# A change to a kernel

A Trainium2 kernel in Tile. Each change is traced through the code before it is run; then its result is given, and at the end why.

## The inputs

From the reference program:

~~~python
D_MODEL = 1024
BATCH = 1
SEQ = 128
DEPTH = 2
DEC_BATCH = 1
DEC_SEQ = 1024
PAST_LEN = 128
GRID_W = 64
HEAD_DIM = 64
NA_WIDTH = D_MODEL // 4
NA_HEADS = NA_WIDTH // HEAD_DIM
NA_WIN_R = 8
NA_WIN_C = 16
MLA_WIDTH = D_MODEL // 2
MLA_V = 64
MLA_HEADS = MLA_WIDTH // MLA_V
MLA_NOPE = 64
MLA_ROPE = 32
MLA_Q_RANK = 3 * D_MODEL // 8
MLA_KV_RANK = D_MODEL // 4
SGU_WIDTH = D_MODEL // 4
SGU_GROUPS = 4
SGU_CHUNK = 128
D_FF = 11 * D_MODEL // 4
CONV_W = 3
ROPE_THETA = 10000.0
EPS = 1e-6
Q_BLOCK = 128
NEG_INF = -1e30
NA_SCALE = HEAD_DIM ** -0.5
MLA_SCALE = (MLA_NOPE + MLA_ROPE) ** -0.5
PROJ_SIZES = (NA_WIDTH, NA_WIDTH, NA_WIDTH, MLA_Q_RANK, MLA_KV_RANK, MLA_ROPE, 2 * SGU_WIDTH)
IN_WIDTH = sum(PROJ_SIZES)
kernel_name = 'hybrid_na_mla_sgu_diffusion_step'
~~~

The reference program's inputs, by name, type and shape:

~~~text
x_prompt: float32 [1, 128, 1024]
x_sample: float32 [1, 1024, 1024]
cache_na_k: float32 [1, 2, 128, 4, 64]
cache_na_v: float32 [1, 2, 128, 4, 64]
cache_mla_ckv: float32 [1, 2, 128, 256]
cache_mla_krope: float32 [1, 2, 128, 32]
c: float32 [1, 1024]
c_ctx: float32 [1024]
w_mod: float32 [2, 1024, 6144]
b_mod: float32 [2, 6144]
g_mix: float32 [2, 1024]
w_in: float32 [2, 1024, 1952]
na_rpb: float32 [2, 4, 15, 31]
g_cq: float32 [2, 384]
w_uq: float32 [2, 384, 768]
g_ckv: float32 [2, 256]
w_ukv: float32 [2, 256, 1024]
g_sgu: float32 [2, 256]
w_sgu: float32 [2, 4, 128, 128]
b_sgu: float32 [2, 4, 128]
w_out: float32 [2, 1024, 1024]
g_ffn: float32 [2, 1024]
w_ffn_in: float32 [2, 1024, 5632]
ffn_conv_w: float32 [2, 3, 5632]
ffn_conv_b: float32 [2, 5632]
w_ffn_out: float32 [2, 2816, 1024]
g_final: float32 [1024]
~~~

## The kernel

This version passes the check below. Parts that the changes do not touch are left out, as marked.

~~~python
from contextlib import ExitStack
import numpy as np
import concourse.bass as bass
import concourse.tile as tile
from concourse import mybir
from concourse._compat import with_exitstack
F32 = mybir.dt.float32
F32R = mybir.dt.float32r
I32 = mybir.dt.int32
BF16 = mybir.dt.bfloat16
AF = mybir.ActivationFunctionType
ALU = mybir.AluOpType
AX = mybir.AxisListType
PSUM = bass.MemoryType.PSUM
DRAM = bass.MemoryType.DRAM
L = 2
D = 1024
T = 1152
G = 384
EPS = 1e-6
NEG = -1e30
NA_SCALE = 0.125
MLA_SCALE = float(np.float32(96.0) ** np.float32(-0.5))
FF = 22
CHUNKS = [2, 2, 3, 3, 3, 3, 3, 3]
LAST = len(CHUNKS) - 1
AHEAD = 1
SH_ACT, LO_DVE = (0, 2, 4, 6), (3,)
CP_NA, CP_MLA = "AVA", "AAAAA"
C_I, C_P, C_CM, C_IM, C_ON = 0, 128, 256, 320, 330
NCST = 334
NS = 3
V_GM, V_GF, V_GCQ, V_GCKV, V_CB, V_CW, V_BM, V_GFIN = 0, 8, 16, 19, 21, 65, 197, 245
NVEC = 253
def wtiles(c):
    n = 8 * CHUNKS[c]
    per = 8 if c == LAST else {2: 8, 3: 6}[CHUNKS[c]]
    return per, n // per
def _sched():
    starts = np.cumsum([0] + CHUNKS).tolist()
    out = [("in", i) for i in range(CHUNKS[0])]
    for c in range(1, len(CHUNKS)):
        n = CHUNKS[c] if c == LAST else 1
        out += [("in", starts[c] + i) for i in range(n)]
        out.append(("out", c - 1, starts[c - 1]))
        out += [("in", starts[c] + i) for i in range(n, CHUNKS[c])]
    out.append(("out", LAST, starts[-2]))
    return out
SCHED = _sched()
class WeightStream:
    def __init__(self, K, entries):
        self.K = K
        self.e = entries
        self.i = 0
        self.loaded = []
        self.split = {}
    def _load(self, j):
        while len(self.loaded) <= j and len(self.loaded) < len(self.e):
            ap, n, kind = self.e[len(self.loaded)]
            raw = self.K.wr.tile([128, 1024], F32, tag="wraw", name="wraw")
            self.K.nc.sync.dma_start(out=raw[:, 0:n], in_=ap)
            self.loaded.append(raw)
    def _split(self, j):
        if j in self.split or j >= len(self.e) or self.e[j][2] == "raw":
            return
        self._load(j)
        n = self.e[j][1]
        if self.e[j][2] == "hl":
            t = self.K.wh.tile([128, 2, 1024], F32R, tag="whl", name="whl")
            hl = (t[:, 0, 0:n], t[:, 1, 0:n])
        else:
            hl = (self.K.slot("wsh", F32R)[:, 0:n], self.K.slot("wsl", F32R)[:, 0:n])
        self.K.hilo(hl[0], hl[1], self.loaded[j][:, 0:n], pool=True)
        self.split[j] = hl
    def next(self):
        j = self.i
        self.i += 1
        self._load(j + 1)
        self._split(j)
        if self.e[j][2] == "hl":
            self._split(j + 1)
        self._load(j + 2)
        raw = self.loaded[j]
        self.loaded[j] = None
        return self.split.pop(j, None), raw
class Feat:
    def __init__(self, K):
        self.K = K
        self.s = {}
    def _unit(self, g, k, p):
        u = (g * 8 + k) * 2 + p
        if u // 3 not in self.s:
            self.s[u // 3] = self.K.slot("h", F32R)
        return self.s[u // 3][:, (u % 3) * G:(u % 3 + 1) * G]
    def h(self, k, g):
        return self._unit(g, k, 0)
    def l(self, k, g):
        return self._unit(g, k, 1)
class Wide:
    def __init__(self, hh, hl):
        self.hh, self.hl = hh, hl
    def h(self, k, g):
        return self.hh[k][:, g * G:(g + 1) * G]
    def l(self, k, g):
        return self.hl[k][:, g * G:(g + 1) * G]
class Kern:
    def __init__(self, ctx, tc, io):
        self.ctx, self.tc, self.nc, self.io = ctx, tc, tc.nc, io
        P = lambda name, bufs, **kw: ctx.enter_context(tc.tile_pool(name=name, bufs=bufs, **kw))
# ... lines 110 to 114 left out
        self.ptp = P("pt", 2)
        self.tmp_p = P("tmp", 3)
        self.sq_p = P("sq", 2)
        self.st_p = P("st", 6)
# ... lines 119 to 122 left out
    def slot(self, name, dt=F32):
        return self.sp.tile([128, T], dt, tag="s", name=name)
    def tmp(self, name="tmp", dt=F32):
        return self.tmp_p.tile([128, 512], dt, tag="tmp", name=name)
    def sqt(self):
        return self.sq_p.tile([128, G], F32, tag="sq", name="sq")
    def st(self, name):
        return self.st_p.tile([128, 32], F32, tag="st", name=name)
    def hilo(self, hi, lo, src, pool=False):
        self.nc.scalar.copy(hi, src)
        e = self.nc.gpsimd if pool else self.nc.vector
        e.tensor_tensor(out=lo, in0=src, in1=hi.bitcast(F32), op=ALU.subtract)
    def mm3(self, ps, wh, wl, xh, xl, n, order=None):
        order = order or list(range(n))
        mm = self.nc.tensor.matmul
        last = len(order) - 1
        for i, k in enumerate(order):
            mm(ps, wh(k), xh(k), start=(i == 0), stop=False)
            mm(ps, wh(k), xl(k), start=False, stop=False)
            mm(ps, wl(k), xh(k), start=False, stop=(i == last))
    def constants(self):
        nc, io = self.nc, self.io
        c = self.cp.tile([128, NCST], F32, name="cst")
        nc.sync.dma_start(out=c, in_=io["cst"])
        self.I = c[:, C_I:C_I + 128]
# ... lines 148 to 152 left out
        self.vec = [self.cp.tile([128, NVEC], F32, name=f"vec{l}") for l in range(L)]
        self.mod = [self.cp.tile([128, 48, 2], F32, name=f"mod{l}") for l in range(L)]
        self.mpart = self.cp.tile([128, 48, 2], F32, name="mpart")
        self.a1 = [self.cp.tile([128, 8, 2], F32, name=f"a1_{l}") for l in range(L)]
        self.a2 = [self.cp.tile([128, 8, 2], F32, name=f"a2_{l}") for l in range(L)]
        self.junk = self.cp.tile([128, 1024], BF16, name="junk")
        self.krtok = self.cp.tile([128, 9, 32], F32, name="krtok")
    def constants2(self):
        for l in range(L):
            self.nc.scalar.dma_start(out=self.vec[l], in_=self.io["vecs"][l])
    def load_cond(self):
        nc, cc = self.nc, self.io["cc"]
        self.sc = []
        for i in range(2):
            t = self.ptp.tile([128, 1024], F32, tag="pt", name="sc")
            nc.scalar.dma_start(out=t, in_=bass.AP(tensor=cc.tensor, offset=cc[i].offset, ap=[[0, 128], [1, 1024]]))
            nc.scalar.activation(out=t, in_=t, func=AF.Silu)
            self.sc.append(t)
    def mod_tile(self, l, t, conds=(0, 1), raw=None):
        nc = self.nc
        if raw is None:
            raw = self.wm.tile([128, 1024], F32, tag="wm", name="wm")
            nc.sync.dma_start(out=raw, in_=self.io["wmodT"][l, t])
        for c in conds:
            i = nc.vector.scalar_tensor_tensor(
                out=self.junk[:, 0:1024], in0=raw, scalar=1.0, in1=self.sc[c], op0=ALU.mult, op1=ALU.mult,
                accum_out=self.mpart[:, t, c:c + 1])
        return i
    def mod_finish(self, l, c0, c1, conds=(0, 1)):
        nc = self.nc
        s = slice(8 * c0, 8 * c1)
        for c in conds:
            nc.vector.tensor_tensor(out=self.mod[l][:, s, c], in0=self.mpart[:, s, c],
                                    in1=self.vec[l][:, V_BM + 8 * c0:V_BM + 8 * c1], op=ALU.add)
            for chunk, a, gcol in ((1, self.a1[l], V_GM), (4, self.a2[l], V_GF)):
                if c0 <= chunk < c1:
                    nc.vector.scalar_tensor_tensor(
                        out=a[:, :, c], in0=self.mod[l][:, 8 * chunk:8 * chunk + 8, c], scalar=1.0,
                        in1=self.vec[l][:, gcol:gcol + 8], op0=ALU.add, op1=ALU.mult)
    def m(self, l, chunk, k, cond):
        return self.mod[l][:, 8 * chunk + k, cond:cond + 1]
    @staticmethod
    def segs(g):
        return [(0, 128, 1), (128, 384, 0)] if g == 0 else [(g * G, (g + 1) * G, 0)]
    def rsqrt(self, ps, n):
        nc = self.nc
        v, y, t = self.st("rv")[:, 0:n], self.st("ry")[:, 0:n], self.st("rt")[:, 0:n]
        nc.vector.tensor_scalar(out=v, in0=ps, scalar1=EPS, scalar2=None, op0=ALU.add)
        nc.vector.tensor_scalar(out=y.bitcast(I32), in0=v.bitcast(I32), scalar1=1, scalar2=None,
                                op0=ALU.logical_shift_right)
        nc.vector.tensor_scalar(out=y.bitcast(I32), in0=y.bitcast(I32), scalar1=-1.0,
                                scalar2=float(0x5F3759DF), op0=ALU.mult, op1=ALU.add)
        for _ in range(3):
            nc.vector.tensor_tensor(out=t, in0=y, in1=y, op=ALU.mult)
            nc.vector.scalar_tensor_tensor(out=t, in0=t, scalar=-0.5, in1=v, op0=ALU.mult, op1=ALU.mult)
            self.last_rs = nc.vector.scalar_tensor_tensor(out=y, in0=t, scalar=1.5, in1=y, op0=ALU.add, op1=ALU.mult)
        return y
    def sq_begin(self, late=None):
        self.sumsq, self.late, self.srcs = self.slot("sumsq"), late, {}
        self.sqx = self.slot("sqx") if late is not None else None
    def sq_add(self, k, x, g, eng=None):
        nc = self.nc
        cs = slice(g * G, (g + 1) * G)
        sq = lambda o: nc.scalar.activation(out=o, in_=x[:, cs], func=AF.Square)
        direct = (5, 6, 7) if g == self.late else ()
        if k == 0:
# ... lines 219 to 224 left out
        else:
            t = self.sqt()
            sq(t)
            (eng or nc.gpsimd).tensor_tensor(out=self.srcs[g][0], in0=self.srcs[g][0], in1=t, op=ALU.add)
    def stats(self, srcs, onecol, ps):
        for j in range(3):
            for i, s in enumerate(srcs):
                self.nc.tensor.matmul(ps[:, j:j + 1], s[:, j * 128:(j + 1) * 128], self.ones[:, onecol:onecol + 1],
                                      start=(i == 0), stop=(i == len(srcs) - 1))
    def bcast(self, ps, y):
        for i in range(3):
            self.nc.tensor.matmul(ps[:, i * 128:(i + 1) * 128], y[:, i:i + 1].to_broadcast([128, 128]),
                                  self.I, start=True, stop=True)
    def rstd(self, srcs, onecol, bank):
        self.stats(srcs, onecol, bank[:, 384:387])
        y = self.rsqrt(bank[:, 384:387], 3)
        self.bcast(bank, y)
        return bank[:, 0:G]
    def sbank(self, name):
        return self.pS.tile([128, 512], F32, tag="S", name=name)
    def bank(self, name):
        return self.pT.tile([128, 512], F32, tag="T", name=name)
    def obank(self, name):
        return self.pO.tile([128, 512], F32, tag="O", name=name)
    def anybank(self, name):
        self.nb += 1
        return self.sbank(name) if self.nb % 2 else self.bank(name)
    def norm_group(self, x, l, a, shc, g, f, R=None):
        nc = self.nc
        R = self.rstd(self.srcs.pop(g), 0, self.obank("R")) if R is None else R
        for k in range(8):
            t = self.tmp("nt")
            for c0, c1, cond in self.segs(g):
                o = slice(c0 - g * G, c1 - g * G)
                i = nc.vector.scalar_tensor_tensor(out=t[:, o], in0=x[k][:, c0:c1], scalar=a[:, k, cond:cond + 1],
                                                   in1=R[:, o], op0=ALU.mult, op1=ALU.mult)
                sh = self.m(l, shc, k, cond)
                if k in SH_ACT:
                    nc.scalar.activation(out=t[:, o], in_=t[:, o], func=AF.Identity, bias=sh)
                else:
                    i = nc.vector.tensor_scalar(out=t[:, o], in0=t[:, o], scalar1=sh, scalar2=None, op0=ALU.add)
            self.hilo(f.h(k, g), f.l(k, g), t[:, 0:G], pool=k not in LO_DVE)
        self.last_norm = i
    def wx(self, ps, W, f, g, n=8, w=128, w0=0, order=None):
        self.mm3(ps, lambda k: W[0][:, w0 + k * w:w0 + (k + 1) * w], lambda k: W[1][:, w0 + k * w:w0 + (k + 1) * w],
                 lambda k: f.h(k, g), lambda k: f.l(k, g), n, order)
    def xw(self, ps, f, t, W, w, n=8):
        o = slice((t % 3) * 128, (t % 3 + 1) * 128)
        self.mm3(ps, lambda k: f.h(k, t // 3)[:, o], lambda k: f.l(k, t // 3)[:, o],
                 lambda k: W[0](k), lambda k: W[1](k), n)
    def proj(self, W, f, n=8, w=128, order=(0, 1, 2)):
        for g in order:
            ps = self.bank("pj")[:, 0:G]
            self.wx(ps, W, f, g, n, w)
            yield g, slice(g * G, (g + 1) * G), ps
    def tok_weights(self, kper, w):
        his, los = [], []
        for k0 in range(0, 8, kper):
            n = (min(8, k0 + kper) - k0) * w
            _, raw = self.W.next()
            hi, lo = self.slot("twh", F32R), self.slot("twl", F32R)
            self.hilo(hi[:, 0:n], lo[:, 0:n], raw[:, 0:n], pool=True)
            his.append(hi)
            los.append(lo)
        f = lambda a: lambda k: a[k // kper][:, (k % kper) * w:(k % kper + 1) * w]
        return f(his), f(los)
    def mixer(self, l, box):
        f, norm = box.pop()
        odram = self.dp.tile([4, 128, T], F32, name=f"odram{l}")
        mix = self.sgu(l, f, odram, (1, 2, 0) if l == 0 else (0, 1, 2), norm)
        norm = None
        cq, ckv, sums = self.latents(l, f)
        mix()
        mix = None
        self.lat_norm(l, cq, ckv, sums)
        sums = None
        mla = self.mla(l, cq, ckv)
        cq = ckv = None
        self.na(l, f, odram, mla)
        ob = mla["go"]()
        mla = None
        return self.out_proj(l, ob, odram)
    def sgu(self, l, f, odram, order, norm):
# ... lines 308 to 311 left out
        for h in range(2):
            nc.scalar.dma_start(
                out=misc[64 * h:64 * h + 64, 512:768].rearrange("p (a b) -> p a b", b=128),
                in_=bass.AP(tensor=bs.tensor, offset=bs[l, h].offset, ap=[[0, 64], [256, 2], [1, 128]]))
        gs = io["gsgu"]
        nc.scalar.dma_start(out=misc[:, 768:1024],
                            in_=bass.AP(tensor=gs.tensor, offset=gs[l].offset, ap=[[0, 128], [1, 256]]))
        nc.scalar.dma_start(out=tabk[:, 0:512], in_=io["tabk"])
        u = [self.slot("u") for _ in range(2)]
        Ws = [self.W.next()[0] for _ in range(2)]
        for j, g in enumerate(order):
            if norm:
                norm(g)
            if j == 2:
                W = self.tok_weights(3, 320)
# ... lines 327 to 331 left out
        if l == 0:
            with self.tc.issue_after(self.last_norm.ins):
                self.mod_some(0, 2)
        vg = [self.slot("vg") for _ in range(3)]
        ss = self.st("ss")
        for i in range(9):
            t = order[i // 3] * 3 + i % 3
            ps = self.bank("pv")
            self.xw(ps[:, 0:320], f, t, W, 320)
            va = vg[t // 3][:, (t % 3) * 256:(t % 3) * 256 + 256]
            nc.scalar.activation(out=va, in_=ps[:, 0:256], func=AF.Gelu_apprx_tanh)
            sq = self.tmp("vsq")
            nc.scalar.activation(out=sq[:, 0:256], in_=va, func=AF.Square, accum_out=ss[:, t:t + 1])
            if t == 0:
                nc.vector.tensor_copy(self.krtok[:, 0, :], ps[:, 256:288])
                nc.gpsimd.dma_start(out=io["nkr"][l], in_=self.krtok[:, 0, :])
            else:
                r = self.tmp("kr")
                nc.vector.tensor_tensor(out=r[:, 0:64], in0=ps[:, 256:320], in1=tabk[:, (t - 1) * 64:t * 64],
                                        op=ALU.mult)
                nc.gpsimd.tensor_tensor(out=self.krtok[:, t, :], in0=r[:, 0:32], in1=r[:, 32:64], op=ALU.add)
            if l == 0:
                self.mod_some(0, 2)
        sm = self.st("sm")
        nc.vector.tensor_scalar(out=sm[:, 0:9], in0=ss[:, 0:9], scalar1=1.0 / 256, scalar2=None, op0=ALU.mult)
        y = self.rsqrt(sm[:, 0:9], 9)
        def mix():
            oc = [self.slot("oc") for _ in range(2)]
            vt = lambda t: vg[t // 3][:, (t % 3) * 256:(t % 3) * 256 + 256]
            for t in range(9):
                nc.vector.scalar_tensor_tensor(out=vt(t), in0=vt(t), scalar=y[:, t:t + 1], in1=misc[:, 768:1024],
                                               op0=ALU.mult, op1=ALU.mult)
            for t0 in range(0, 9, 3):
                for gp in range(2):
                    ps = self.bank("mx")
                    for t in range(t0, t0 + 3):
                        for h in range(2):
                            c = gp * 128 + h * 64
                            nc.tensor.matmul(ps[64 * h:64 * h + 64, (t - t0) * 128:(t - t0) * 128 + 128], vt(t)[:, c:c + 64],
                                             misc[:, 2 * c:2 * c + 128], start=True, stop=True)
                    mt = self.tmp("mt")
                    b = misc[:, 512 + gp * 128:512 + gp * 128 + 128].unsqueeze(1).to_broadcast([128, 3, 128])
                    r3 = lambda a: a[:, 0:G].rearrange("p (t x) -> p t x", x=128)
                    nc.vector.tensor_tensor(out=r3(mt), in0=r3(ps), in1=b, op=ALU.add)
                    cs = slice(t0 * 128, (t0 + 3) * 128)
                    nc.gpsimd.tensor_tensor(out=oc[gp][:, cs], in0=mt[:, 0:G], in1=u[gp][:, cs], op=ALU.mult)
            for gp in range(2):
                nc.sync.dma_start(out=odram[2 + gp], in_=oc[gp])
        return mix
    def latents(self, l, f):
        nc = self.nc
        raws, sums = [], []
        for n in (3, 2):
            s = self.slot("ssum")
            for i in range(n):
                W, _ = self.W.next()
                r = self.slot("lat")
                for g, cs, ps in self.proj(W, f):
                    nc.vector.tensor_copy(r[:, cs], ps)
                    if i == 0:
                        nc.scalar.activation(out=s[:, cs], in_=r[:, cs], func=AF.Square)
                    else:
                        t = self.tmp("lsq")
                        nc.scalar.activation(out=t[:, 0:G], in_=r[:, cs], func=AF.Square)
                        nc.gpsimd.tensor_tensor(out=s[:, cs], in0=s[:, cs], in1=t[:, 0:G], op=ALU.add)
                raws.append(r)
                if l == 0:
                    self.mod_some(0, 3)
            sums.append(s)
        return raws[:3], raws[3:], sums
    def lat_norm(self, l, cq, ckv, sums):
        nc, vec = self.nc, self.vec[l]
        for g in range(3):
            cs = slice(g * G, (g + 1) * G)
            for raws, onecol, gcol, bank in ((ckv, 2, V_GCKV, self.obank), (cq, 1, V_GCQ, self.sbank)):
                R = self.rstd([sums[onecol - 1][:, cs]], onecol, bank("R"))
                for k, r in enumerate(raws):
                    nc.vector.scalar_tensor_tensor(out=r[:, cs], in0=r[:, cs], scalar=vec[:, gcol + k:gcol + k + 1],
                                                   in1=R, op0=ALU.mult, op1=ALU.mult)
        for k in range(2):
            nc.sync.dma_start(out=self.io["nckv"][l, k], in_=ckv[k][:, 0:128])
    def emit_T(self, u, i):
        nc = self.nc
        blocks = u["tb"][i]
        n = len(blocks) * 128
        Tt = self.bank("T")
        for b, (s, pc) in enumerate(blocks):
            nc.tensor.transpose(Tt[:, b * 128:(b + 1) * 128], u["P"][s][:, pc:pc + 128], self.I)
        if i % 2 == 0:
            u["pt"] = self.ptp.tile([128, 1024], F32, tag="pt", name="PT")
        PT = u["pt"][:, (i % 2) * 512:(i % 2) * 512 + n]
        (nc.scalar.copy if u["cp"][i] == "A" else nc.vector.tensor_copy)(PT, Tt[:, 0:n])
        u["PT"][i] = PT
    def emit_PV(self, u, i):
        nc = self.nc
        if i == 0:
            u["O"] = self.obank("O")
            u["nop"] = [0, 0]
        PT = u["PT"].pop(i)
        for w, c0, n, o0, grp in u["pv"][i]:
            u["nop"][grp] += 1
            nc.tensor.matmul(u["O"][64 * grp:64 * grp + 64, o0:o0 + n], w, PT[:, c0:c0 + n],
                             start=(u["nop"][grp] == 1), stop=(u["nop"][grp] == u["tot"][grp]))
    def emit_fin(self, u):
        nc = self.nc
        O = u["O"]
        r = self.st("rr")
        nc.vector.reciprocal(r[:, 0:2], u["sm"][:, 0:2])
        for s in range(2):
            nc.tensor.matmul(O[64 * s:64 * s + 64, 256:384], r[:, s:s + 1].to_broadcast([128, 64]), self.I,
                             start=True, stop=True)
        c = self.tmp("cb")
        nc.scalar.copy(c[0:64, 0:256], O[64:128, 0:256])
        nc.vector.tensor_tensor(out=c[0:64, 0:256], in0=O[0:64, 0:256], in1=c[0:64, 0:256], op=ALU.add)
# ... lines 446 to 450 left out
        if "dma" in u:
            nc.sync.dma_start(out=u["dma"], in_=d)
    def run_units(self, units):
        prev = None
        for u in units + [None]:
            nb = len(prev["tb"]) if prev else 0
            done_t = done_pv = 0
            def step(upto):
                nonlocal done_t, done_pv
                while done_pv < upto:
                    while done_t < min(done_pv + 4, nb):
                        self.emit_T(prev, done_t)
                        done_t += 1
                    self.emit_PV(prev, done_pv)
                    done_pv += 1
            if u:
                u["tot"] = [0, 0]
                for b in u["pv"]:
                    for *_, grp in b:
                        u["tot"][grp] += 1
                u["S"](u, 0)
            step(nb // 2)
            if u:
                u["S"](u, 1)
            step(nb)
            if prev:
                self.emit_fin(prev)
                for fn in prev.get("after", ()):
                    fn()
            prev = u
    def na(self, l, f, odram, mla):
        nc, io = self.nc, self.io
        units = []
        raw = {}
        for nm in ("q", "k"):
            for i in range(2):
                W, _ = self.W.next()
                r = raw[nm, i] = self.slot(nm + "raw")
                for g, cs, ps in self.proj(W, f):
                    if nm == "k":
                        nc.vector.tensor_copy(r[:, cs], ps)
                    else:
                        nc.scalar.mul(r[:, cs], ps, -NA_SCALE)
                if nm == "k":
                    nc.sync.dma_start(out=io["nk"][l, i], in_=r[:, 0:128])
        r = None
        kso = self.slot("kso", F32R)
        ksv = kso[:, 0:512].rearrange("p (h x) -> p h x", x=128)
        st = {}
        def head(h):
            i, hh = h // 2, h % 2
            ck = self.tmp("ck")
            nc.scalar.dma_start(out=ck[:, 0:128], in_=io["cak"][l, i])
            rows = slice(64 * hh, 64 * hh + 64)
            QH, QL, KS = self.slot("QH", F32R), self.slot("QL", F32R), self.slot("KS", F32R)
            q, k = raw["q", i][rows, :], raw["k", i][rows, :]
            if hh:
                raw["q", i] = raw["k", i] = None
            for o in (0, 64):
                nc.scalar.copy(QH[o:o + 64, :], q)
            for o in (0, 64):
                e = nc.gpsimd if o else nc.vector
                e.tensor_tensor(out=QL[o:o + 64, :], in0=q, in1=QH[64 * hh:64 * hh + 64, :].bitcast(F32),
                                op=ALU.subtract)
            other = slice(64 - 64 * hh, 128 - 64 * hh)
            for dst_h, dst_l, src in ((KS[rows, 128:T], KS[other, 128:T], k[:, 128:T]),
                                      (KS[rows, 0:128], KS[other, 0:128], ck[rows, 0:128]),
                                      (ksv[rows, h, :], ksv[other, h, :], k[:, 0:128])):
                nc.scalar.copy(dst_h, src)
                nc.gpsimd.tensor_tensor(out=dst_l, in0=src, in1=dst_h.bitcast(F32), op=ALU.subtract)
            st[h] = (QH, QL, KS)
        def bias(h):
            Tr = self.wm.tile([128, 1024], F32, tag="wm", name="Tr")
            rp = io["rpbp"]
            for half in range(2):
                nc.gpsimd.dma_start(
                    out=Tr[64 * half:64 * half + 64, 0:896].rearrange("p (r c) -> p r c", c=64),
                    in_=bass.AP(tensor=rp.tensor, offset=rp[l, h, 1 - half].offset, ap=[[1, 64], [127, 14], [1, 64]]))
            BE, BI = self.slot("BE"), self.slot("BI")
            for j in range(2):
                ps = self.pT.tile([128, 512], F32, tag="T", name="bp")
                nc.tensor.matmul(ps[:, 0:448], self.Perm, Tr[:, j * 448:(j + 1) * 448], start=True, stop=True)
                nc.vector.tensor_tensor(out=BE[:, j * 448:(j + 1) * 448].rearrange("p (r c) -> p r c", c=64),
                                        in0=ps[:, 0:448].rearrange("p (r c) -> p r c", c=64),
                                        in1=self.cmask.unsqueeze(1).to_broadcast([128, 7, 64]), op=ALU.add)
            nc.gpsimd.memset(BI[:, 0:128], 0.0)
            nc.gpsimd.tensor_tensor(out=BI[:, 128:768].rearrange("p (r c) -> p r c", c=64),
                                    in0=BE[:, 128:768].rearrange("p (r c) -> p r c", c=64),
                                    in1=self.imask.unsqueeze(2).to_broadcast([128, 10, 64]), op=ALU.add)
            st["b", h] = (BE, BI)
        def S(h, j, u, s):
            QH, QL, KS = st[h]
            BE, BI = st["b", h]
# ... lines 544 to 547 left out
            base = KS[:, 0:1]
            c0 = 128 + a * 64
            kseg = bass.AP(tensor=KS.tensor, offset=base.offset, ap=[list(KS.ap[0]), [c0, 2], [1, 128]])
            qs = slice(128 + 128 * j, 256 + 128 * j)
            n1 = (nk - 1) * 128
            o = p0[:, 0:256].rearrange("p (a b) -> p a b", b=128)
            for i, Q in enumerate((QH, QL)):
                nc.tensor.matmul(o, Q[:, qs], kseg, start=(i == 0), stop=(i == 1))
            for i, Q in enumerate((QH, QL)):
                nc.tensor.matmul(p1[:, 0:n1], Q[:, qs], KS[:, c0 + 128:c0 + nk * 128], start=(i == 0), stop=(i == 1))
            P = self.slot("P")
            mx = self.st("mx")
# ... lines 560 to 570 left out
            n = 128 + nk * 128
            nc.scalar.activation(out=P[:, 0:n], in_=P[:, 0:n], func=AF.Exp, bias=mx[:, i:i + 1], scale=-1.0,
                                 accum_out=u["sm"][:, s:s + 1])
            u["P"][s] = P
        head(0)
        bias(0)
        Wv = [self.W.next()[0] for _ in range(2)]
        Wv = [lambda k, p=p, Wv=Wv: Wv[k // 4][p][:, k % 4 * 256:k % 4 * 256 + 256] for p in range(2)]
        V = [self.slot("V") for _ in range(3)]
        vt = lambda kt: V[kt // 4][:, (kt % 4) * 256:(kt % 4) * 256 + 256]
        nc.scalar.dma_start(out=vt(0), in_=io["cav"][l])
        for t in range(9):
            ps = self.bank("pva")[:, 0:256]
            self.xw(ps, f, t, Wv, 256)
            nc.scalar.copy(vt(t or 9), ps)
            if t == 0:
                nc.sync.dma_start(out=io["nv"][l], in_=vt(9))
        f = Wv = None
        for i in range(2):
            for hh in range(2):
                h = 2 * i + hh
                for p in range(4):
                    ja, jb = 2 * p, 2 * p + 1
                    kv = lambda kt, h=h: vt(kt)[:, h * 64:(h + 1) * 64]
                    inner = p in (1, 2)
                    k0 = ja - 2 if inner else (0 if p == 0 else 4)
                    o = 1 if inner else 0
                    seq = [(0, 0, 0)] + [(1 + k0 + o + d, 128 * (d + 1 + o), 128 * (d + 1)) for d in range(4)]
                    tb, pv = [], []
                    for i2 in range(0, 5, 2):
                        tb.append([(s, c) for _, ca, cb in seq[i2:i2 + 2] for s, c in ((0, ca), (1, cb))])
                        pv.append([(kv(kt), 256 * a, 256, 0, a) for a, (kt, _, _) in enumerate(seq[i2:i2 + 2])])
                    if inner:
                        tb[2] += [(0, 128), (1, 640)]
                        pv[2] += [(kv(1 + k0), 256, 128, 0, 1), (kv(k0 + 6), 384, 128, 128, 1)]
                    else:
                        pv[2] = [(pv[2][0][0], 128 * a, 128, 128 * a, a) for a in range(2)]
                    def Sf(u, s, h=h, p=p):
                        S(h, 2 * p + s, u, s)
                    u = {"S": Sf, "tb": tb, "pv": pv, "P": {}, "PT": {}, "cp": CP_NA,
                         "dma": odram[i][64 * hh:64 * hh + 64, 128 + 256 * p:384 + 256 * p]}
                    units.append(u)
        def ctx_half(i):
            ps = self.pT.tile([128, 512], F32, tag="T", name="cS")
            for hh in range(2):
                QH, QL, _ = st[2 * i + hh]
                for j, Q in enumerate((QH, QL)):
                    nc.tensor.matmul(ps[:, hh * 128:hh * 128 + 128], Q[:, 0:128], ksv[:, 2 * i + hh, :],
                                     start=(j == 0), stop=(j == 1))
            self.ctx_softmax(ps, 2, -1.0)
            self.ctx_pv(2, lambda j: vt(9)[:, (2 * i + j) * 64:(2 * i + j + 1) * 64])
            nc.sync.dma_start(out=odram[i][:, 0:128], in_=self.ctx_o[:, 0:128])
        def drop(h):
            st.pop(h)
            st.pop(("b", h))
        after = {0: [lambda: head(1), lambda: bias(1)], 1: [mla["kv"]], 2: [mla["q"]], 3: [],
                 4: [lambda: head(2), lambda: bias(2)],
                 7: [lambda: ctx_half(0), lambda: drop(0), lambda: drop(1)], 8: [lambda: head(3), lambda: bias(3)],
                 9: [mla["kr"]], 12: [mla["v"]], 14: [mla["begin"]],
                 15: [lambda: ctx_half(1)]}
        for i, a in after.items():
            units[i]["after"] = a
        self.run_units(units)
    def ctx_softmax(self, ps, n, scale):
        nc = self.nc
        w = n * 128
        mx = self.st("cmx")
        v = lambda a: a.rearrange("p (h x) -> p h x", x=128)
        nc.vector.tensor_reduce(out=mx[:, 0:n], in_=v(ps[:, 0:w]), axis=AX.X, op=ALU.max if scale > 0 else ALU.min)
        P = self.slot("cP")
        nc.vector.tensor_tensor(out=v(P[:, 0:w]), in0=v(ps[:, 0:w]),
                                in1=mx[:, 0:n].unsqueeze(2).to_broadcast([128, n, 128]), op=ALU.subtract)
        nc.scalar.activation(out=P[:, 0:w], in_=P[:, 0:w], func=AF.Exp, scale=scale)
        sm = self.st("csm")
        nc.vector.tensor_reduce(out=sm[:, 0:n], in_=v(P[:, 0:w]), axis=AX.X, op=ALU.add)
        nc.vector.reciprocal(sm[:, 8:8 + n], sm[:, 0:n])
        self.cP, self.crr = P, sm[:, 8:8 + n]
    def ctx_pv(self, n, V):
        nc = self.nc
        P, rr = self.cP, self.crr
        w = n * 128
        Tt = self.bank("T")
        for j in range(n):
            nc.tensor.transpose(Tt[:, j * 128:j * 128 + 128], P[:, j * 128:j * 128 + 128], self.I)
        PT = self.tmp("cPT")
        nc.scalar.copy(PT[:, 0:w], Tt[:, 0:w])
        O = self.obank("cO")
        at = lambda j, o: O[64 * (j % 2):64 * (j % 2) + 64, o + (j // 2) * 128:o + (j // 2) * 128 + 128]
        for j in range(n):
            nc.tensor.matmul(at(j, 0), V(j), PT[:, j * 128:j * 128 + 128], start=True, stop=True)
        for j in range(n):
            nc.tensor.matmul(at(j, 256), rr[:, j:j + 1].to_broadcast([128, 64]), self.I, start=True, stop=True)
        c = self.ctx_o = self.tmp("co")
        nc.scalar.copy(c[:, 0:w // 2], O[:, 256:256 + w // 2])
        nc.vector.tensor_tensor(out=c[:, 0:w // 2], in0=O[:, 0:w // 2], in1=c[:, 0:w // 2], op=ALU.mult)
    def mla(self, l, cq, ckv):
        nc, io = self.nc, self.io
        lo, hi = slice(0, 64), slice(64, 128)
        krow = (hi, lo)
        nrow = (lo, hi)
        m = {}
        def split_kv():
            C1 = m["C1"] = self.slot("C1")
            kvh = [self.slot("kvh", F32R) for _ in range(2)]
            kvl = [self.slot("kvl", F32R) for _ in range(2)]
            m["kvf"] = Wide(kvh, kvl)
            cc = self.tmp("cckv")
            nc.scalar.dma_start(out=cc[:, 0:256], in_=io["cckv"][l])
            for k in range(2):
                self.hilo(kvh[k][:, 0:128], kvl[k][:, 0:128], cc[:, k * 128:(k + 1) * 128], pool=True)
                nc.scalar.copy(C1[:, k * 128:(k + 1) * 128], ckv[k][:, 0:128])
                self.hilo(kvh[k][:, 128:T], kvl[k][:, 128:T], ckv[k][:, 128:T], pool=True)
                ckv[k] = None
        def split_q():
            qh = [self.slot("cqh", F32R) for _ in range(3)]
            ql = [self.slot("cql", F32R) for _ in range(3)]
            m["qf"] = Wide(qh, ql)
            for k in range(3):
                self.hilo(qh[k], ql[k], cq[k], pool=True)
                cq[k] = None
        def rope_k():
            kH = m["kH"] = [self.slot("kH", F32R) for _ in range(2)]
            kL = m["kL"] = [self.slot("kL", F32R) for _ in range(2)]
            ckr = self.tmp("ckr")
            nc.scalar.dma_start(out=ckr[:, 0:128], in_=io["ckr"][l])
            for i in range(2):
                r = krow[i]
                self.hilo(kH[i][r, 0:128], kL[i][r, 0:128], ckr[r, 0:128], pool=True)
            for t0 in range(0, 9, 4):
                n = min(4, 9 - t0)
                Tt = self.bank("krT")
                kk = self.tmp("kk")
                for t in range(t0, t0 + n):
                    o = (t - t0) * 128
                    nc.gpsimd.tensor_copy(kk[:, o:o + 128].rearrange("p (a b) -> p a b", b=32),
                                          self.krtok[:, t, :].unsqueeze(1).to_broadcast([128, 4, 32]))
                    nc.tensor.transpose(Tt[:, o:o + 128], kk[:, o:o + 128], self.I)
                a = 0
                if t0 == 0:
                    nc.vector.tensor_copy(m["C1"][:, 768:896], Tt[:, 0:128])
                    a = 128
                o = slice(t0 * 128 + a, (t0 + n) * 128)
                for i in range(2):
                    r = krow[i]
                    self.hilo(kH[i][r, o], kL[i][r, o], Tt[r, a:n * 128])
        def vprep():
            C1 = m["C1"]
            W, raw = self.W.next()
            Vt = [self.slot("mV") for _ in range(5)]
            vt = m["vt"] = lambda kt: Vt[kt // 2][:, (kt % 2) * 512:(kt % 2) * 512 + 512]
            ps = self.bank("vo")
            for k in range(2):
                nc.tensor.matmul(ps, C1[:, k * 128:(k + 1) * 128], raw[:, k * 512:(k + 1) * 512], start=(k == 0),
                                 stop=(k == 1))
            nc.vector.tensor_copy(C1[:, 256:768], ps)
            for t in range(9):
                ps = self.bank("mv")
                self.xw(ps, m["kvf"], t, [lambda k, w=w: w[:, k * 512:(k + 1) * 512] for w in W], 512, 2)
                nc.scalar.copy(vt(t), ps)
        def begin():
            d["go"] = self.mla_run(l, m)
        d = {"kv": split_kv, "q": split_q, "kr": rope_k, "v": vprep, "begin": begin}
        return d
    def mla_run(self, l, m):
        nc, io = self.nc, self.io
        lo, hi = slice(0, 64), slice(64, 128)
        krow = (hi, lo)
        nrow = (lo, hi)
        C1, C2, kvf, qf, kH, kL, vt = m["C1"], self.slot("C2"), m["kvf"], m["qf"], m["kH"], m["kL"], m["vt"]
        m.clear()
        ckown = C1[:, 0:256].rearrange("p (k x) -> p k x", x=128)
        vown, krown = C1[:, 256:768], C1[:, 768:896]
        kown = C2[:, 0:512].rearrange("p (h x) -> p h x", x=128)
        qown = C2[:, 512:1024].rearrange("p (h x) -> p h x", x=128)
        tab = self.slot("tabq")
        nc.scalar.dma_start(out=tab, in_=io["tabq"])
        ob = [None] * 4
        qs = {}
        kraw = {}
        def kprep(pr):
            W, raw = self.W.next()
            ps = self.pT.tile([128, 512], F32, tag="T", name="ko")
            for k in range(2):
                nc.tensor.matmul(ps[:, 0:128], raw[:, k * 128:(k + 1) * 128], ckown[:, k, :], start=(k == 0), stop=(k == 1))
            for hh in range(2):
                j = (2 * pr + hh) % 4
                nc.scalar.copy(kown[nrow[hh], j, :], ps[nrow[hh], 0:128])
                nc.gpsimd.tensor_copy(kown[krow[hh], j, :], krown[krow[hh], :])
            k1 = self.slot("k1raw")
            kraw[pr] = k1
            for g, cs, ps in self.proj(W, kvf, n=2):
                self.hilo(kH[0][lo, cs], kL[0][lo, cs], ps[lo])
                nc.scalar.copy(k1[hi, cs], ps[hi])
        def kprep1(pr):
            k1 = kraw.pop(pr)
            self.hilo(kH[1][hi, :], kL[1][hi, :], k1[hi, :], pool=True)
        def qprep(h):
            W, _ = self.W.next()
            QH, QL = self.slot("mqh", F32R), self.slot("mql", F32R)
            for g, cs, ps in self.proj(W, qf, n=3):
                t = self.tmp("mq")
                r, nr = krow[h % 2], nrow[h % 2]
                nc.vector.tensor_tensor(out=t[r, 0:G], in0=ps[r], in1=tab[r, cs], op=ALU.mult)
                nc.scalar.mul(t[nr, 0:G], ps[nr], -1.0)
                self.hilo(QH[:, cs], QL[:, cs], t[:, 0:G], pool=True)
                if g == 0:
                    nc.gpsimd.tensor_copy(qown[:, h % 4, :], t[:, 0:128])
            qs[h] = (QH, QL)
        def S(h, j, u, s):
            if s == 0 and u.get("pre"):
                u["pre"]()
            QH, QL = qs[h]
            kh, kl = kH[h % 2], kL[h % 2]
            q0 = slice(128 + 128 * j, 256 + 128 * j)
            P = self.slot("P")
            mx = self.st("mx")
            for b in range(3):
                o = self.sbank("S")[:, 0:G]
                cs = slice(b * G, (b + 1) * G)
                nc.tensor.matmul(o, QH[:, q0], kh[:, cs], start=True, stop=False)
                nc.tensor.matmul(o, QH[:, q0], kl[:, cs], start=False, stop=False)
                nc.tensor.matmul(o, QL[:, q0], kh[:, cs], start=False, stop=True)
                nc.vector.tensor_tensor_reduce(out=P[:, cs], in0=o, in1=self.zero.to_broadcast([128, G]),
                                               op0=ALU.add, op1=ALU.min, scale=MLA_SCALE,
                                               scalar=(mx[:, b - 1:b] if b else 3e38), accum_out=mx[:, b:b + 1])
            if s == 0:
                u["sm"] = self.st("sm")
            nc.scalar.activation(out=P, in_=P, func=AF.Exp, bias=mx[:, 2:3], scale=-1.0, accum_out=u["sm"][:, s:s + 1])
            u["P"][s] = P
        def ctx_att(half):
            ps = self.pT.tile([128, 512], F32, tag="T", name="cS")
            for j in range(4):
                nc.tensor.matmul(ps[:, j * 128:j * 128 + 128], qown[:, j, :], kown[:, j, :], start=True, stop=True)
            self.ctx_softmax(ps, 4, -MLA_SCALE)
            self.ctx_pv(4, lambda j: vown[:, (half * 4 + j) * 64:(half * 4 + j + 1) * 64])
            for j in range(2):
                nc.scalar.copy(ob[half * 2 + j][:, 0:128], self.ctx_o[:, j * 128:(j + 1) * 128])
        units = []
        for h in range(8):
            for p in range(4):
# ... lines 811 to 815 left out
                pv.append([(8, 128 * a, 128, 128 * a, a) for a in range(2)])
                u = {"S": lambda u, s, h=h, p=p: S(h, 2 * p + s, u, s), "tb": tb, "pv": pv, "P": {}, "PT": {},
                     "cp": CP_MLA, "h": h, "p": p}
                units.append(u)
        def pre(h):
            if h % 2 == 0:
                ob[h // 2] = self.slot("ob")
                kprep(h // 2)
            else:
                kprep1(h // 2)
            qprep(h)
        def first(u):
            h, p = u["h"], u["p"]
            if p == 0 and h % 4 == 3:
                ctx_att(h // 4)
            u["pv"] = [[(vt(kt)[:, h * 64:(h + 1) * 64], *a) for kt, *a in b] for b in u["pv"]]
            u["dst"] = ob[h // 2][64 * (h % 2):64 * (h % 2) + 64, 128 + 256 * p:384 + 256 * p]
        for u in units:
            u["pre"] = lambda u=u: first(u)
        for h in range(7):
            units[4 * h + AHEAD]["after"] = [lambda h=h: pre(h + 1)]
        pre(0)
        def go():
            self.run_units(units)
            return ob
        return go
    def out_proj(self, l, ob, odram):
# ... lines 843 to 853 left out
        for k in order:
            oh[k], ol[k] = self.slot("oh", F32R), self.slot("ol", F32R)
            self.hilo(oh[k], ol[k], o[k])
            o[k] = None
        for i in range(4):
# ... lines 859 to 866 left out
        def blk(m, W, g):
            p = self.anybank("wo")[:, 0:G]
            self.wx(p, W, of, g, order=order)
            self.resid(x[m], p, l, 2, m, g)
            self.sq_add(m, x[m], g)
            while todo and todo[0][0] <= m and todo[0][1] <= g:
                todo.pop(0)[2]()
        todo = []
        for m in range(6):
            W, _ = self.W.next()
# ... lines 877 to 886 left out
    def resid(self, x, ps, l, chunk, m, g):
        for c0, c1, cond in self.segs(g):
            self.nc.vector.scalar_tensor_tensor(out=x[:, c0:c1], in0=ps[:, c0 - g * G:c1 - g * G],
                                                scalar=self.m(l, chunk, m, cond), in1=x[:, c0:c1],
                                                op0=ALU.mult, op1=ALU.add)
# ... lines 892 to 897 left out
        def tap(i, p, s, d, n):
            nc.vector.scalar_tensor_tensor(out=acc[:, d:d + n], in0=p[:, s:s + n], scalar=w(i), in1=acc[:, d:d + n],
                                           op0=ALU.mult, op1=ALU.add)
# ... lines 901 to 946 left out
            def blk(m, g, Ws):
                ps = self.anybank("o")
                un = lambda p: lambda k: Ws[(m * n + k) // per][p][:, (m * n + k) % per * 128:((m * n + k) % per + 1) * 128]
                self.mm3(ps[:, 0:G], un(0), un(1), lambda k: af.h(k, g), lambda k: af.l(k, g), n)
                self.resid(x[m], ps, l, 5, m, g)
# ... lines 952 to 963 left out
                def fin(g):
                    if l + 1 < L:
                        self.norm_group(x, l + 1, self.a1[l + 1], 0, g, out)
                    else:
                        self.final_group(x, g)
# ... lines 969 to 980 left out
    def final_group(self, x, g):
        nc = self.nc
        R = self.rstd(self.srcs.pop(g), 0, self.obank("R"))
        cs = slice(g * G, (g + 1) * G)
        for k in range(8):
            if k % 3 == 0:
                y = self.slot("yt")
            t = y[:, k % 3 * G:(k % 3 + 1) * G]
            nc.vector.scalar_tensor_tensor(out=t, in0=x[k][:, cs], scalar=self.vec[0][:, V_GFIN + k:V_GFIN + k + 1],
                                           in1=R, op0=ALU.mult, op1=ALU.mult)
            nc.sync.dma_start(out=self.io["yT"][k, :, cs], in_=t)
    def weights(self):
# ... lines 993 to 1023 left out
        return e
    def mod_some(self, l, n):
        for _ in range(n):
            if self.mt < 48:
                r = self.slot("wmraw")[:, 0:1024]
                self.nc.sync.dma_start(out=r, in_=self.io["wmodT"][l, self.mt])
                self.mod_tile(l, self.mt, raw=r)
                self.mt += 1
                if self.mt == 48:
                    self.mod_finish(l, 2, 6)
    def run(self):
# ... lines 1035 to 1044 left out
        self.sc = [self.ptp.tile([128, 1024], F32, tag="pt", name="sc") for _ in range(2)]
# ... lines 1046 to 1053 left out
        def load_x(g):
            for k in range(8):
                cs = slice(g * G, (g + 1) * G)
                nc.sync.dma_start(out=x[k][:, cs], in_=io["xT"][k, :, cs])
# ... lines 1058 to 1067 left out
        R = {1: self.rstd(self.srcs.pop(1), 0, self.bank("R"))}
# ... lines 1069 to 1094 left out
        self.xdram = self.dp.tile([8, 128, T], F32, name="xdram")
# ... lines 1096 to 1098 left out
        def norm0(g, f=f):
            x = xs.pop(g)
            self.norm_group(x, 0, self.a1[0], 0, g, f, R.pop(g))
            if g:
                n = {1: 2, 2: 0}[g]
                for k in range(8):
                    self.sq_add(k, x[k], n, nc.vector)
                R[n] = self.rstd(self.srcs.pop(n), 0, self.bank("R"))
# ... lines 1107 to 1111 left out
def hybrid_step(ctx, tc, io):
    k = Kern(ctx, tc, io)
    k.run()
def _rope_tables():
    t = np.arange(1024)
    inv = (np.float32(10000.0) ** (-np.arange(8, dtype=np.float32) / np.float32(8))).astype(np.float32)
    ar = (t // 64).astype(np.float32)[:, None] * inv
    ac = (t % 64).astype(np.float32)[:, None] * inv
    cr, sr, cc, sc = np.cos(ar), np.sin(ar), np.cos(ac), np.sin(ac)
    C = np.concatenate([cr, cr, cc, cc], 1).astype(np.float32)
    S = np.concatenate([-sr, sr, -sc, sc], 1).astype(np.float32)
    return C, S
_SWAP = np.array(list(range(8, 16)) + list(range(0, 8)) + list(range(24, 32)) + list(range(16, 24)))
def _ktiles(w):
    K, N = w.shape
    return np.ascontiguousarray(w.reshape(K // 128, 128, N).transpose(1, 0, 2))
def _cols(v):
    return np.ascontiguousarray(v.reshape(-1, 128).T)
def _layout(a):
# ... lines 1131 to 1145 left out
        qa, ka, va, cq, ckv, kr, u, v = [w[:, o[i]:o[i + 1]] for i in range(8)]
# ... lines 1147 to 1158 left out
        kv = a["w_ukv"][l].reshape(256, 8, 128)
# ... lines 1160 to 1178 left out
    kr = a["cache_mla_krope"][0].transpose(0, 2, 1)
# ... lines 1180 to 1198 left out
    C, S = _rope_tables()
# ... lines 1200 to 1207 left out
_OUTS = {"yT": (8, 128, T), "nk": (L, 2, 128, 128), "nv": (L, 128, 256), "nckv": (L, 2, 128, 128), "nkr": (L, 128, 32)}
def kernel(**inputs):
# ... lines 1210 to 1213 left out
    io = {k: nc.dram_tensor(k, v.shape, F32, kind="ExternalInput").ap() for k, v in arrays.items()}
    for k, s in _OUTS.items():
        io[k] = nc.dram_tensor(k, s, F32, kind="ExternalOutput").ap()
# ... lines 1217 to 1230 left out
~~~

## The check

Each version is built for the chip and then run in the instruction-level simulator with its race detector on. The run must end, and the outputs must be finite and agree with the reference within bounds. A version can fail by a data race, a semaphore race, a deadlock, NaN or inf, wrong values, a read of memory that it has not written, or a refusal by the build. The simulator fills memory that was never written with NaN and refuses most reads of bytes that still belong to an earlier tile. Tile gives a tile its slot at its first write; tiles of one tag take their slots in the order in which the code first writes them, while other ready work may be reordered; a deadlock over slots is found when the kernel is built.

## Change 1, to the kernel above

~~~diff
--- before.py
+++ after.py
@@ -25,6 +25,8 @@
 CHUNKS = [2, 2, 3, 3, 3, 3, 3, 3]
 LAST = len(CHUNKS) - 1
 AHEAD = 1
+KN = dict(mv=[2] * 9, ml=3, mq=0, mva=0, early={}, kvp=(1, 1), qp=(1, 1, 1),
+          after={0: "h1 b1", 1: "kv", 2: "q", 4: "h2 b2", 7: "c0 d0 d1", 8: "h3 b3", 9: "kr", 12: "v", 14: "begin", 15: "c1"})
 SH_ACT, LO_DVE = (0, 2, 4, 6), (3,)
 CP_NA, CP_MLA = "AVA", "AAAAA"
 C_I, C_P, C_CM, C_IM, C_ON = 0, 128, 256, 320, 330
@@ -351,7 +353,7 @@
                                         op=ALU.mult)
                 nc.gpsimd.tensor_tensor(out=self.krtok[:, t, :], in0=r[:, 0:32], in1=r[:, 32:64], op=ALU.add)
             if l == 0:
-                self.mod_some(0, 2)
+                self.mod_some(0, KN["mv"][i])
         sm = self.st("sm")
         nc.vector.tensor_scalar(out=sm[:, 0:9], in0=ss[:, 0:9], scalar1=1.0 / 256, scalar2=None, op0=ALU.mult)
         y = self.rsqrt(sm[:, 0:9], 9)
@@ -396,7 +398,7 @@
                         nc.gpsimd.tensor_tensor(out=s[:, cs], in0=s[:, cs], in1=t[:, 0:G], op=ALU.add)
                 raws.append(r)
                 if l == 0:
-                    self.mod_some(0, 3)
+                    self.mod_some(0, KN["ml"])
             sums.append(s)
         return raws[:3], raws[3:], sums
     def lat_norm(self, l, cq, ckv, sums):
@@ -491,6 +493,11 @@
                         nc.vector.tensor_copy(r[:, cs], ps)
                     else:
                         nc.scalar.mul(r[:, cs], ps, -NA_SCALE)
+                if l == 0:
+                    self.mod_some(0, KN["mq"])
+                if (nm, i) in KN["early"]:
+                    for z in KN["early"][nm, i]:
+                        mla[z]()
                 if nm == "k":
                     nc.sync.dma_start(out=io["nk"][l, i], in_=r[:, 0:128])
         r = None
@@ -583,6 +590,8 @@
             ps = self.bank("pva")[:, 0:256]
             self.xw(ps, f, t, Wv, 256)
             nc.scalar.copy(vt(t or 9), ps)
+            if l == 0:
+                self.mod_some(0, KN["mva"])
             if t == 0:
                 nc.sync.dma_start(out=io["nv"][l], in_=vt(9))
         f = Wv = None
@@ -623,13 +632,11 @@
         def drop(h):
             st.pop(h)
             st.pop(("b", h))
-        after = {0: [lambda: head(1), lambda: bias(1)], 1: [mla["kv"]], 2: [mla["q"]], 3: [],
-                 4: [lambda: head(2), lambda: bias(2)],
-                 7: [lambda: ctx_half(0), lambda: drop(0), lambda: drop(1)], 8: [lambda: head(3), lambda: bias(3)],
-                 9: [mla["kr"]], 12: [mla["v"]], 14: [mla["begin"]],
-                 15: [lambda: ctx_half(1)]}
-        for i, a in after.items():
-            units[i]["after"] = a
+        fn = {"h1": lambda: head(1), "h2": lambda: head(2), "h3": lambda: head(3), "b1": lambda: bias(1),
+              "b2": lambda: bias(2), "b3": lambda: bias(3), "c0": lambda: ctx_half(0), "c1": lambda: ctx_half(1),
+              "d0": lambda: drop(0), "d1": lambda: drop(1), **mla, "begin": mla["begin"]}
+        for i, a in KN["after"].items():
+            units[i]["after"] = [fn[z] for z in a.split()]
         self.run_units(units)
     def ctx_softmax(self, ps, n, scale):
         nc = self.nc
@@ -679,14 +686,14 @@
             for k in range(2):
                 self.hilo(kvh[k][:, 0:128], kvl[k][:, 0:128], cc[:, k * 128:(k + 1) * 128], pool=True)
                 nc.scalar.copy(C1[:, k * 128:(k + 1) * 128], ckv[k][:, 0:128])
-                self.hilo(kvh[k][:, 128:T], kvl[k][:, 128:T], ckv[k][:, 128:T], pool=True)
+                self.hilo(kvh[k][:, 128:T], kvl[k][:, 128:T], ckv[k][:, 128:T], pool=KN["kvp"][k])
                 ckv[k] = None
         def split_q():
             qh = [self.slot("cqh", F32R) for _ in range(3)]
             ql = [self.slot("cql", F32R) for _ in range(3)]
             m["qf"] = Wide(qh, ql)
             for k in range(3):
-                self.hilo(qh[k], ql[k], cq[k], pool=True)
+                self.hilo(qh[k], ql[k], cq[k], pool=KN["qp"][k])
                 cq[k] = None
         def rope_k():
             kH = m["kH"] = [self.slot("kH", F32R) for _ in range(2)]
@@ -699,12 +706,10 @@
             for t0 in range(0, 9, 4):
                 n = min(4, 9 - t0)
                 Tt = self.bank("krT")
-                kk = self.tmp("kk")
                 for t in range(t0, t0 + n):
                     o = (t - t0) * 128
-                    nc.gpsimd.tensor_copy(kk[:, o:o + 128].rearrange("p (a b) -> p a b", b=32),
-                                          self.krtok[:, t, :].unsqueeze(1).to_broadcast([128, 4, 32]))
-                    nc.tensor.transpose(Tt[:, o:o + 128], kk[:, o:o + 128], self.I)
+                    nc.tensor.matmul(Tt[:, o:o + 128], self.krtok[:, t, :].unsqueeze(1).to_broadcast([128, 4, 32]), self.I,
+                                     start=True, stop=True)
                 a = 0
                 if t0 == 0:
                     nc.vector.tensor_copy(m["C1"][:, 768:896], Tt[:, 0:128])
~~~

### Trace

**Step 1. The diff, in order.**
- New global `KN`: counts `mv`, `ml`, `mq`, `mva`, empty `early`, flags `kvp` and `qp`, and an `after` table of strings.
- `sgu`: the `mod_some` count becomes `KN["mv"][i]`.
- `latents`: the count becomes `KN["ml"]`.
- `na`, projection loop: `mod_some(0, KN["mq"])` and a lookup in `early`.
- `na`, V loop: `mod_some(0, KN["mva"])`.
- `na`, callbacks: a dict `fn` plus strings replace the literal `after`.
- `split_kv`, `split_q`: the pool flags come from `KN`.
- `rope_k`: tile `kk` (tag "tmp"), its GpSimd copies and the PE transposes go. A matmul with a broadcast of `krtok` as stationary operand and `self.I` as moving operand writes the same columns of `Tt` (tag "T").

**Step 2. The counts.** `mv=[2] * 9` has indices 0 to 8. The loop is `for i in range(9)`, and no printed line in its body rebinds `i`. Trips 0, 4 and 8 each pass 2, as before. `ml=3` over five latent tiles asks for at most 15 tiles, as before. With `mq=0` and `mva=0` the body is `for _ in range(n)` over `range(0)`, so no slot, DMA or vector instruction is emitted. The sequence of "s" first writes in `sgu`, `latents` and `na` is therefore the old one.

**Step 3. The early hook.** `(nm, i) in KN["early"]` tests a tuple such as `("q", 0)` against `{}`. It is false on all four trips, so `mla[z]()` never runs and `z` is never bound there.

**Step 4. The callback table.** Could a name be missing or the order differ?
- `**mla` supplies "kv", "q", "kr", "v" and "begin", from `d = {"kv": split_kv, "q": split_q, "kr": rope_k, "v": vprep, "begin": begin}`. The second "begin" entry is the same function.
- Unit 0, "h1 b1": head(1), bias(1). Unit 4: head(2), bias(2). Unit 7, "c0 d0 d1": ctx_half(0), drop(0), drop(1). Unit 8: head(3), bias(3).
- Units 1, 2, 9, 12, 14 and 15 run kv, q, kr, v, begin and c1, as before.
- Unit 3 formerly got an empty list; `prev.get("after", ())` gives an empty tuple.
- Units number 16, so index 15 exists.

The lambdas carry literal arguments, so the loop variable `i` cannot leak into them.

**Step 5. Lifetimes.** The code sets names to None (`cq[k] = None`, `f = Wv = None`), so a longer-held reference is worth asking about. `fn` holds closures and no tile. The closures reach lists and dicts (`m`, `st`, `raw`) that the old literal `after` also reached. No function stored in `fn` closes over `fn`, so it ends with `na`, before `ob = mla["go"]()`. Nothing holds a tile longer.

**Step 6. The pool flags.** `kvp=(1, 1)` is indexed by k in 0..1, and `qp=(1, 1, 1)` by k in 0..2. `e = self.nc.gpsimd if pool else self.nc.vector` takes GpSimd for 1. Sources and destinations are the same SBUF tiles, so the engine and its neighbours are unchanged.

**Step 7. The value of the new matmul.** A matmul computes `lhsT.T @ rhs`. The stationary operand is `krtok[:, t, :]` [128, 32], then [128, 1, 32], then [128, 4, 32]: 128 columns, where column 32a+b holds `krtok[:, t, b]`. With the identity, output row 32a+b, column n is `krtok[n, t, b]`. The old path copied the same four repeats into `kk[:, o:o + 128]` and transposed them. The layouts are equal.
- t0=0: n=4, t=0..3, o=0, 128, 256, 384.
- t0=4: t=4..7, the same columns.
- t0=8: n=1, t=8, o=0.

The readers cover `a:n * 128`, which is 128:512 plus 0:128 for C1, then 0:512, then 0:128. Every byte read is written.

**Step 8. Precision and finiteness.** Both operands are F32, not F32R, as in `bcast`, which sends y through `self.I` this way. Each sum is one value times 1 plus zeros. An inf or NaN times 0 would spread, so `krtok` must be fully written. In `sgu` t=0 is a `vector.tensor_copy` over 32 columns and t=1..8 are the GpSimd adds, all on 128 partitions. `order` covers groups 0 to 2, so nine tiles are written before `na` starts.

**Step 9. Legality of the stationary operand.** Is a three-level pattern with step 0 allowed? Partitions come from dim 0, one row each; later dims are element steps, here [0, 4] and [1, 32]. The Trainium skill's SBUF page gives operands a start address and step/count pairs in a 4-D layout, and asks that dim 0 step one row. A step of 0 in a stationary operand already occurs in `y[:, i:i + 1].to_broadcast([128, 128])`. What remains is whether the builder compares ranks of the 2-D output and 3-D weights; no printed line decides that. In counts, M is 128 against 128 output partitions, and N is 128 against 128 output columns. The output piece is 512 bytes, inside one 2 KiB bank. SBUF operands and a PSUM output suit TensorE.

**Step 10. PSUM bits.** Four matmuls go into one bank with `start=True`, each clearing the bits of the whole bank. Could one lose another's data? The Trainium skill's PSUM page says that the clear touches bits, not data; each output is overwritten in its own 128 columns and nothing accumulates later. Row tiling does not arise, since K=128 uses all rows. The earlier columns survive until the copies.

**Step 11. Ordering after the removal.** The block removed carried the wait of GpSimd on `krtok` and of PE on `kk`. Now PE reads `krtok` directly, a tracked tile whose writers are VectorE and GpSimd, so the read-after-write wait is generated for PE. Layer 1's `sgu` rewrites `krtok`; the write-after-read against the layer 0 matmuls is tracked the same way. The `nkr` DMA only reads. The ACT and VectorE reads of `Tt` wait for the matmuls as they did for the transposes, and same-bank pairs of engines are serialised.

**Step 12. Slots.** Tag "tmp" has 3 slots. `rope_k` formerly took `ckr` plus three `kk` tiles; now only `ckr`, whose readers are the `hilo` calls just after its DMA. The "T" requests stay one per t0. No tile is added, so no new wait for a slot and no growth in space arises.

**Step 13. Forecast.** All constants in `KN` reproduce the old schedule, and the only altered computation gives the old values. The riskiest new access is PE's read of `self.krtok[:, t, :]` as a broadcast stationary operand. Its bytes are closed by the writes to `self.krtok[:, t, :]` in `sgu`, and its zero step by the `bcast` matmul. A refusal over the operand's rank is the remaining doubt. The version should pass.

Verdict before the run: it passes the check (chance of passing: 90 in 100).

### Result

The version was refused by the build.

~~~text
AssertionError: matmul: the stationary operand (lhsT) lowers to [[288, 128], [0, 4], [1, 32]], which must be a [K, M] pattern with exactly one free dimension (got 3 dims including the partition dim); slice or rearrange lhsT so its free dims merge (the compiler back end: "RHS AP can only have one free dimension")
  line 305, in mixer: self.na(l, f, odram, mla)
  line 640, in na: self.run_units(units)
  line 481, in run_units: fn()
  line 711, in rope_k: nc.tensor.matmul(Tt[:, o:o + 128], self.krtok[:, t, :].unsqueeze(1).to_broadcast([128, 4, 32]), self.I,
~~~

## Trying a fix

The build refuses the new matmul in `rope_k`. Its `lhsT` is `self.krtok[:, t, :].unsqueeze(1).to_broadcast([128, 4, 32])`, which the message lowers to `[[288, 128], [0, 4], [1, 32]]`: 128 partitions in rows of 9 * 32 = 288 elements, then two free dimensions. Only one is allowed. Steps [0, 4] and [1, 32] cannot merge, since one step cannot repeat 32 columns four times. `bcast` stays legal because its repeat of one column is a single [0, 128]. Step 9 accepted the pattern and doubted only a rank comparison; step 13 kept that doubt. The old code avoided this by copying the repeats into `kk`. A repair that keeps `kk` out must still fill all 128 rows of `Tt`. Four matmuls with plain 32-column weights do so, without enlarging `krtok` in SBUF. No other printed matmul has this form.

~~~diff
--- before.py
+++ after.py
@@ -709,6 +709,7 @@
                 for t in range(t0, t0 + n):
                     o = (t - t0) * 128
-                    nc.tensor.matmul(Tt[:, o:o + 128], self.krtok[:, t, :].unsqueeze(1).to_broadcast([128, 4, 32]), self.I,
-                                     start=True, stop=True)
+                    for q in range(4):
+                        nc.tensor.matmul(Tt[32 * q:32 * q + 32, o:o + 128], self.krtok[:, t, :], self.I,
+                                         start=True, stop=True)
                 a = 0
                 if t0 == 0:
~~~

`self.krtok[:, t, :]` lowers to one free dimension, [1, 32]. Four outputs starting at partitions 0, 32, 64 and 96 fill every row that the copies read, with the values of the old transpose. Each start clears bits, not data, and nothing accumulates. Matmuls rise from 9 to 36 per layer, with no new tile. The new risk is a builder limit on outputs starting at 32 or 96, since printed code uses only 0 and 64; the Trainium skill's TensorE page allows all four. Chance of passing: 83 in 100.

The patched version passed the check.

The run confirms that 32-column weights are accepted, that outputs starting at partitions 32 and 96 build, and that the values agree with the reference. It does not show how the patched version behaves on a chip, where it was not run. The patch cures the fault for the check and adds no wait on another engine; `kk` stays out. It gives up the single matmul per `t`.

## Why change 1 failed

The deciding rule is the builder's: outside the DoubleRow modes, the weights of a matmul take a pattern whose free dimensions merge into one, so a repeat of a run of several columns cannot be made in that pattern and must be made elsewhere, for example before the matmul or by several matmuls. The removed lines were protected because GpSimd wrote the four repeats out into `kk[:, o:o + 128]`, a contiguous run, before PE read it. The patched version puts the repeat in the output's start partition instead.

On a chip. The build refuses this version, so no program exists and nothing reaches a chip.

The trace in hindsight. Step 9 went wrong. It leaned on "A step of 0 in a stationary operand already occurs in `y[:, i:i + 1].to_broadcast([128, 128])`", which shows that step 0 is accepted, not that two free dimensions are. The 4-D layout on the SBUF page is a general operand encoding; taking it as the limit for a stationary operand was unchecked. Step 13 repeated the error when it took the zero step as settled by the `bcast` matmul and forecast a pass.

The printed code held a hint: its other stationary operands are single slices or single-column broadcasts with one free dimension, while two free dimensions appear on the moving side, as in `kseg` with `[c0, 2], [1, 128]`.

Steps 7 and 11 hold: the patched version still lets PE read `krtok` directly, yields the layout of step 7, and passed with the race detector on.

To carry over. When a change feeds a view straight to a matmul as lhsT, outside the DoubleRow modes, write out its step/count pairs and check that the free dims merge into one; a broadcast of a run of several columns, unlike that of one column, does not merge.
